# A change to a kernel

A Trainium2 kernel in Tile. Each change is traced through the code before it is run; then its result is given, and at the end why.

## The inputs

From the reference program:

~~~python
D_MODEL = 1024
BATCH = 1
SEQ = 256
DEPTH = 1
GRID_W = 64
CTX_LEN = 256
D_MIX = D_MODEL
D_POOL = D_MIX // 2
POOL_WINDOWS = (2, 4, 8, 16)
POOL_GW = D_POOL // len(POOL_WINDOWS)
D_ATTN = D_MIX - D_POOL
NA_HEADS = 8
NA_HEAD_DIM = D_ATTN // NA_HEADS
NA_KH_MAX = 8
NA_KW = 16
D_IN = D_POOL + 3 * D_ATTN
PEER_HEADS = 8
PEER_NKEYS = 128
PEER_N_EXPERTS = PEER_NKEYS * PEER_NKEYS
PEER_TOPK = 16
PEER_DKEY = 256
PEER_TOKEN_BLOCK = 128
N_MOD = 6
EPS = 1e-6
HG_HEADS = 8
HG_DK = 128
HG_DV = 128
HG_WIDTH = HG_HEADS * HG_DK
HG_VWIDTH = HG_HEADS * HG_DV
HG_CHUNK = 64
NSA_HEADS = 16
NSA_KV = 4
NSA_GROUP = NSA_HEADS // NSA_KV
NSA_DH = 64
NSA_WIDTH = NSA_HEADS * NSA_DH
NSA_KVW = NSA_KV * NSA_DH
CMP_LEN = 32
CMP_STRIDE = 16
CMP_HIDDEN = 256
SEL_BLOCK = 64
SEL_TOPK = 16
WINDOW = 512
Q_BLOCK = 64
ROPE_THETA = 500000.0
ROPE_DIM = NSA_DH // 4
D_FF = 4 * D_MODEL
PLE_DIM = 256
NEG = -1e30
N_IN = int(sum(IN_SIZES))
_drawn_inputs = setup_inputs
def setup_inputs(seed=0):
    out = dict(first_inputs(seed))
    for name, value in second_inputs(seed + 1).items():
        if name != "x":
            out[name + "_2"] = value
    return out
def setup_inputs(seed=0):
    import zlib
    import numpy as np
    out = dict(_drawn_inputs(seed))
    spreads = {}
    factors = {'ada_b': 3.403, 'norm1_g': 3.552, 'na_rpb': 8.0, 'cmp_pe_k_2': 8.0, 'norm2_g': 3.219}
    for name, (base, spread) in spreads.items():
        noise = np.random.default_rng([zlib.crc32(name.encode()), seed]).standard_normal(out[name].shape)
        drawn = base * np.exp(spread * noise) if base else spread * noise
        out[name] = jnp.asarray(drawn.astype(out[name].dtype))
    for name, factor in factors.items():
        out[name] = (out[name] * factor).astype(out[name].dtype)
    return out
~~~

## The kernel

This version passes the check below. Parts that the changes do not touch are left out, as marked.

~~~python
import math
from contextlib import ExitStack
import numpy as np
import concourse.bass as bass
import concourse.tile as tile
from concourse import mybir
from concourse.masks import make_identity
F32 = mybir.dt.float32
F32R = mybir.dt.float32r
BF16 = mybir.dt.bfloat16
U32 = mybir.dt.uint32
AF = mybir.ActivationFunctionType
ALU = mybir.AluOpType
AX = mybir.AxisListType
PSUM = bass.MemoryType.PSUM
EPS = 1e-6
NEG = -1e30
D = 1024
# ... lines 19 to 66 left out
def _layout(inputs):
    a = {k: np.asarray(v) for k, v in inputs.items()}
    I = _shape_constants()
    I["x"] = a["x"][0].reshape(2, 128, D)
    I["ctx"] = a["ctx"][0].reshape(2, 128, D)
# ... lines 72 to 74 left out
    I["ada_2"] = np.ascontiguousarray(a["ada_w"][0][:, 2048:].reshape(8, 128, 4, D).transpose(2, 0, 1, 3))
# ... lines 76 to 92 left out
    bias = np.where(inside[None], rpb[:, ro, co], np.float32(NEG))
    I["bias"] = np.ascontiguousarray(bias.reshape(8, 2, 128, T)).astype(np.float32)
# ... lines 95 to 99 left out
    I["final_g"] = a["final_g"].reshape(1, D)
# ... lines 101 to 133 left out
def _plan():
# ... lines 135 to 146 left out
    for h in range(8):
        if h == 4:
            p += [("w2_nq", 1, k) for k in range(4)]
        for i, w in enumerate(("w2_hq", "w2_hf")):
            p.append((w, h))
            if h < 2:
                p.append(("cw1_v", 2 * h + i))
# ... lines 154 to 159 left out
class Feed:
# ... lines 161 to 164 left out
    def fetch(self):
        while len(self.blocks) < min(len(self.keys), self.used + self.ahead):
# ... lines 167 to 169 left out
            self.blocks.append(w)
# ... lines 171 to 173 left out
    def next(self):
# ... lines 175 to 180 left out
class Engine:
# ... lines 182 to 191 left out
    def cost(self, op, out, args, kwargs):
# ... lines 193 to 201 left out
        at = sum(hasattr(x, "shape") for x in [kwargs.get("scale"), kwargs.get("bias"), *args[1:]])
# ... lines 203 to 215 left out
    def add(self, key):
        super().add(key)
        self.time[key] = self.net.done.get(self.net.who(), (0.0, ""))
class Net:
    def __init__(self, tc, I, out):
        self.tc, self.nc, self.I, self.out = tc, Engines(self, tc.nc), I, out
        self.plan = _plan()
        self.used = self.loaded = self.high = self.low = 0
        self.blocks = {}
        self.late = []
# ... lines 226 to 232 stand in the diff
        nc, tc = self.nc, self.tc
        self.es = es
        self.const = es.enter_context(tc.tile_pool(name="const", bufs=1))
        self.stream = es.enter_context(tc.tile_pool(name="stream", bufs=3))
        self.res = es.enter_context(tc.tile_pool(name="res", bufs=1))
        self.ident = self.const.tile([128, 128], F32, name="ident")
        make_identity(tc.nc, self.ident)
        self.identr = self.const.tile([128, 128], F32R, name="identr")
        tc.nc.scalar.activation(self.identr, self.ident, AF.Copy)
        self.nhalf = self.const.tile([128, 16], F32, name="nhalf")
# ... lines 243 to 248 left out
    def psum(self, es, name, npt=4, nacc=4):
        self.ps = es.enter_context(self.tc.tile_pool(name=name, bufs=4, space=PSUM, reuse_waits="tile"))
        self.npt, self.nacc, self.rings = npt, nacc, {}
    def acc(self, name):
        return self.ps.tile([128, 512], F32, name=name, tag="acc", bufs=self.nacc)
    def pt(self, name, hold=1):
        return self.ring(self.ps, [128, 512], name, "pt", self.npt, hold)
    def ring(self, pool, shape, name, tag, bufs, hold):
# ... lines 257 to 264 left out
        r.append((g, self.steps.get(g, 0) + 1 + hold))
        return pool.tile(shape, F32, name=name, tag=tag, bufs=bufs)
    def advance(self, g, force=False):
        self.running.append(g)
        self.steps.setdefault(g, 0)
        self.force.append(force)
        r = next(g, self)
# ... lines 272 to 283 left out
    def prepare(self, more=0, held=0):
# ... lines 285 to 298 left out
        while self.high < last(2 - held):
            wh = self.stream.tile([128, 1024], F32R, name="w_hi", tag="w_hi", bufs=3)
            self.running.append(("w", self.high))
            nc.scalar.activation(wh, self.blocks[self.high][0], AF.Copy)
            self.running.pop()
            self.blocks[self.high].append(wh)
# ... lines 305 to 307 left out
    def low_part(self, engine=None):
        w, wh = self.blocks[self.low]
        wl = self.stream.tile([128, 1024], F32R, name="w_lo", tag="w_lo", bufs=3)
        self.running.append(("w", self.low))
        if engine is None:
            there = self.done["w", self.low][0] + HOP
            by = lambda e, t: max(self.busy[e], there) + t
            engine = self.nc.gpsimd if by("pool", 2.3) < by("dve", 1.14) + self.offload else self.nc.vector
        engine.tensor_tensor(wl, w, wh.bitcast(F32), op=ALU.subtract)
        self.running.pop()
        self.blocks[self.low].append(wl)
# ... lines 319 to 330 left out
    def count(self, engine, cost):
        who = self.who()
        t, last = self.done.get(who, (0.0, engine))
        self.busy[engine] = max(self.busy[engine], t + (0.0 if last == engine else 0.33 if last == "pe" else HOP)) + cost
        self.done[who] = self.busy[engine], engine
# ... lines 336 to 339 left out
    def ready(self, *keys):
# ... lines 341 to 344 left out
        if not self.force[-1] and self.done[who][0] + HOP > self.busy["pe"] - self.margin:
# ... lines 346 to 352 left out
    def step(self, force=False):
        while self.wait and len(self.active) < self.depth:
            self.active.append(self.wait.pop(0))
        if not force and max(self.busy["dve"], self.busy["act"]) > self.busy["pe"] + self.backlog:
            return False
        self.active = [g for g in self.active if g not in self.ended]
        for g in list(self.active):
            if g in self.ended:
                continue
            if force or self.done[g][0] + HOP <= self.busy["pe"] - self.margin:
                if self.advance(g, force) != "blocked":
                    return True
        if force:
            assert self.wait, "nothing can go on"
            self.active.append(self.wait.pop(0))
# ... lines 368 to 373 left out
                self.step(True)
    def flush(self):
        late, self.late = self.late, []
        for f in late:
            self.running.append(f)
            self.done[f] = self.busy["pe"], "pe"
            f()
            self.running.pop()
    def apart(self, g):
        self.running.append(g)
# ... lines 384 to 390 stand in the diff
        if low():
            self.low_part()
        self.flush()
        while True:
            if low():
                self.low_part()
            if not self.step():
                break
    def split(self, hi, lo, x, scalar=False):
        if scalar:
# ... lines 401 to 403 left out
        self.nc.vector.tensor_tensor(lo, x, hi.bitcast(F32), op=ALU.subtract)
    def rstd(self, ss, n, name="rstd"):
        k = ss.shape[1]
        v = self.small.tile([128, k], F32, name="ms" + str(k), tag="ms" + str(k))
        self.nc.vector.tensor_scalar(v, ss, 1.0 / n, EPS, op0=ALU.mult, op1=ALU.add)
        r = self.small.tile([128, k], F32, name=name + str(k), tag="rstd" + str(k))
        self.nc.gpsimd.tensor_tensor(r, v, self.nhalf[:, :k], op=ALU.pow)
        return r
    def sumsq(self, pool, x, vector=False):
        nc = self.nc
        junk = pool.tile([128, D], F32, name="junk", tag="junk", bufs=1)[:, :x.shape[1]]
        ss = self.small.tile([128, 1], F32, name="ss", tag="ss")
# ... lines 416 to 420 left out
    def normed(self, pool, x, vector=True):
        nc = self.nc
        r = self.rstd(self.sumsq(pool, x), D)
        y = pool.tile([128, D], F32, name="normed", tag="normed", bufs=2)
# ... lines 425 to 429 left out
    def transposed(self, rows, k2):
        p = self.pt("tp")
        for s in range(2):
            kc = 2 * k2 + s
            for tt in range(2):
                self.nc.tensor.transpose(p[:, s * 256 + tt * 128:s * 256 + (tt + 1) * 128],
                                         rows[tt][:, kc * 128:(kc + 1) * 128], self.ident)
        return p
    def parts(self, hi, lo, p):
        self.nc.scalar.activation(hi, p, AF.Copy)
        self.nc.vector.tensor_tensor(lo, p, hi.bitcast(F32), op=ALU.subtract)
    def to_cols(self, pool, rows, hi, lo, scale=None, shift=None, k2s=range(4)):
        for k2 in k2s:
            p = self.transposed(rows, k2).rearrange("p (s t) -> p s t", s=2)
            kc = slice(2 * k2, 2 * k2 + 2)
# ... lines 445 to 447 left out
            if shift is None:
                list(self.scaled_parts(hi[:, kc], lo[:, kc], p, (2 * k2, 2 * k2 + 1), scale))
                continue
            xt = pool.tile([128, 2, T], F32, name="xt", tag="xt", bufs=2)
            for s in range(2):
                k = 2 * k2 + s
                self.nc.scalar.activation(xt[:, s], p[:, s], AF.Identity, scale=scale[:, k:k + 1], bias=shift[:, k:k + 1])
            self.split(hi[:, kc], lo[:, kc], xt)
    def scaled_parts(self, hi, lo, p, ks, scale):
# ... lines 457 to 459 left out
        for i, k in enumerate(ks):
            self.nc.vector.scalar_tensor_tensor(lo[:, i], p[:, i], scale[:, k:k + 1], hi.bitcast(F32)[:, i],
                                                op0=ALU.mult, op1=ALU.subtract)
    def to_cols_of(self, tt, rows, hi, lo, scale=None):
        nc = self.nc
        t = slice(tt * 128, tt * 128 + 128)
        for h in range(2):
            ks = slice(4 * h, 4 * h + 4)
            p = self.pt("tp").rearrange("p (i t) -> p i t", i=4)
            for i in range(4):
                kc = 4 * h + i
                nc.tensor.transpose(p[:, i], rows[:, kc * 128:(kc + 1) * 128], self.ident)
# ... lines 472 to 488 left out
    def gemm_rows(self, xh, xl, name, evac, at=(), nk2=4, tts=(0, 1), between=None, before=None, lead=None, last=False):
# ... lines 490 to 499 left out
        for k in ks:
# ... lines 501 to 503 left out
            if len(tts) > 2 and k[0] == nk2 - 1:
                for tt in tts:
                    for s in range(2):
                        product(k[0], s, tt, *ws[0][1:])
                    self.late.append(lambda tt=tt: evac(tt, accs[tt]))
# ... lines 509 to 514 left out
            else:
                for tt in tts:
# ... lines 517 to 525 left out
                    if k[-1] == nk2 - 1:
                        self.late.append(lambda tt=tt: evac(tt, accs[tt]))
            if between:
                between()
        if not last and len(tts) == 2:
            for tt in tts:
                self.late.append(lambda tt=tt: evac(tt, accs[tt]))
    def gemm_cols(self, xh, xl, name, at, n, evac):
# ... lines 534 to 540 left out
        self.late.append(lambda: evac(a))
# ... lines 542 to 545 left out
        nc.scalar.activation(th, cc, AF.Tanh, scale=0.5)
# ... lines 547 to 553 left out
    def mod_cols(self, pool, feed, c, out, beside=None):
        nc = self.nc
        acc = self.acc("mod")
        for k2 in range(4):
            w = feed.next()
# ... lines 559 to 564 left out
        def evac():
            r = pool.tile([128, 512], F32, name="modr", tag="gx", bufs=2)
            nc.scalar.activation(r, acc, AF.Copy)
            self.side(turn(r), first=True)
        def turn(r):
            p = self.pt("modt", 0)
            for i in range(4):
                nc.tensor.transpose(p[:, i * 128:(i + 1) * 128], r[:, i * 128:(i + 1) * 128], self.ident)
            nc.vector.tensor_tensor(out, p.rearrange("p (i m) -> p i m", m=128)[:, :, 0:128:64],
                                    self.adabc[:, 4 * c:4 * c + 4, None].to_broadcast([128, 4, 2]), op=ALU.add)
            self.marks.add(("mod", c))
            yield
        self.late.append(evac)
    def mod_beside(self, pool, feed, c, out):
        nc = self.nc
        a = pool.tile([128, 2, 512], F32, name="mbes", tag="ada")
        def turn():
            p = self.pt("mb", 0)
            for i in range(4):
                for v in range(2):
                    nc.tensor.matmul(p[:, 2 * i + v:2 * i + v + 1], a[:, v, i * 128:(i + 1) * 128], self.ones[:, :1],
                                     start=True, stop=True)
            nc.vector.tensor_tensor(out, p[:, :8].rearrange("p (i v) -> p i v", v=2),
                                    self.adabc[:, 4 * c:4 * c + 4, None].to_broadcast([128, 4, 2]), op=ALU.add)
            self.marks.add(("mod", c))
            yield
        def steps():
            for k2 in range(4):
                w = feed.next()
# ... lines 594 to 601 left out
                if k2 == 3:
                    self.side(turn())
# ... lines 604 to 606 left out
    def mod_steps(self, pool, feed, done, a=None):
# ... lines 608 to 610 left out
        if not given:
            if n > 1:
                self.until(("msum", n - 1))
            a = pool.tile([128, D], F32, name="msum", tag="msum", bufs=1)
        for kc in range(8):
            w = feed.next()
# ... lines 617 to 621 left out
            if kc == 7:
                if given:
                    self.late.append(lambda: done(a))
# ... lines 625 to 631 left out
    def mod_rows(self, dst, b, a):
        nc = self.nc
        for half in range(2):
            s = slice(half * 512, half * 512 + 512)
            p = self.pt("mr")
            nc.tensor.matmul(p, self.ones, a[:, s], start=True, stop=True)
            nc.vector.tensor_tensor(dst[half], p, b[half], op=ALU.add)
    def mod_col(self, out, chunk, a):
        nc = self.nc
        p = self.pt("mc")
# ... lines 642 to 644 left out
    def first(self):
        nc, I, tc = self.nc, self.I, self.tc
        self.hh = self.res.tile([128, 8, T], F32R, name="hh")
        self.hl = self.res.tile([128, 8, T], F32R, name="hl")
        self.g2 = self.res.tile([128, 8], F32, name="g2")
        with ExitStack() as es:
            self.psum(es, "ps1")
            self.small = es.enter_context(tc.tile_pool(name="small", bufs=4))
            pool = es.enter_context(tc.tile_pool(name="b1", bufs=1))
            self.modulation(pool)
            self.x = [self.res.tile([128, D], F32, name=f"x{t}") for t in range(2)]
            ctx = [pool.tile([128, D], F32, name=f"ctx{t}") for t in range(2)]
            n1 = self.load(pool, "n1", [128, 8], I["norm1"])
            n2 = self.load(pool, "n2", [128, 8], I["norm2"])
            big = pool.tile([128, 4, D], F32, name="ring", tag="khl")
            ring = [big[:, i] for i in range(4)]
            for t in ("mh", "ml"):
                r = pool.tile([128, 2, D], F32, name="ring2", tag=t)
                ring += [r[:, 0], r[:, 1]]
            keys = []
            for nt in MODS:
                for k in range(4):
                    keys.append(("ada_1", nt, k))
                    if (nt, k) in BESIDE:
                        keys.append(("ada_1", 1, BESIDE.index((nt, k))))
# ... lines 670 to 683 left out
            xn = [pool.tile([128, D], F32, name="normed", tag="normed", bufs=2) for _ in range(2)]
            def norms(rows, out):
                rs = [self.rstd(self.sumsq(pool, r), D) for r in rows]
# ... lines 687 to 690 left out
            def cols(h):
                c = slice(4 * h, 4 * h + 4)
# ... lines 693 to 695 left out
                for k2 in (2 * h, 2 * h + 1):
                    ps = [self.transposed(y, k2) for y in (xn, ctx)]
                    yield
                    xm = pool.tile([128, 2, 512], F32, name="xm", tag="pT", bufs=3)
                    for s in range(2):
                        kc = 2 * k2 + s
                        for i in range(2):
                            nc.scalar.activation(xm[:, s, i * T:(i + 1) * T], ps[i][:, s * T:(s + 1) * T], AF.Identity,
                                                 scale=s1[:, kc, i:i + 1], bias=sh1[:, kc, i:i + 1])
# ... lines 705 to 730 left out
            sh2 = self.sh2 = self.const.tile([128, 8], F32, name="sh2")
            sc2 = pool.tile([128, 8], F32, name="sc2")
            def rest(k2):
# ... lines 734 to 737 left out
                g1 = pool.tile([128, D], F32, name="g1", tag="ctx0")
                halved = lambda x: [x[:, :512], x[:, 512:]]
                gb = self.load(pool, "gb", [128, D], I["ada_b"][:, 2 * D:3 * D].to_broadcast([128, D]), tag="normed", bufs=2)
                feed = Feed(self, [("ada_2", c, k) for c in range(4) for k in range(8)],
                            lambda i: pool.tile([128, D], F32, name="w_ada", tag=("ctx1", "junk", "ada")[i % 3]), 2, nc.gpsimd)
                def mods():
                    yield from self.mod_steps(pool, feed, lambda a: self.mod_rows(halved(g1), halved(gb), a))
                    yield from self.mod_steps(pool, feed, lambda a: self.mod_col(sh2, 3, a))
# ... lines 746 to 752 left out
                self.tick, self.pause, self.next = step, 2.4, self.busy["pe"] + 2.4
# ... lines 754 to 760 left out
            px = pool.tile([128, 2, 512], F32, name="px", tag="normed", bufs=2)
            rows = pool.tile([128, 4, 2, 128], F32, name="rows", tag="normed", bufs=2)
# ... lines 763 to 766 left out
            self.keys0 = self.load(self.res, "keys0", [128, 2, 128], I["keys"][:, :2], nc.sync)
            bias, near = {}, {}
            def load_bias(h):
                for tt in range(2):
                    if h > 1:
                        self.until(("bias", h - 2, tt), lambda: near[h - 2, tt])
                    bias[h, tt] = self.load(pool, "bias", [128, T], I["bias"][h, tt], nc.sync, bufs=4)
            def pooled(g):
                p = self.pt("pool")
# ... lines 776 to 781 left out
                p = self.pt("pool2")
# ... lines 783 to 788 left out
            for b in range(4):
                if b == 3:
                    self.gemm_rows(xh, xl, "wi_pool", lambda tt, a: nc.scalar.activation(px[:, tt], a, AF.Copy))
                    self.flush()
                    self.side(*[pooled(g) for g in range(4)], first=True)
                for i in range(4 if b > 1 else 0):
                    k = 2 * b - 4 + i // 2, i % 2
                    self.until(("s", *k), lambda: near[k])
                qs = pool.tile([128, 2, T], F32R, name="qs", tag="qs", bufs=2)
                kh, kl = khl[:, b % 2, 0], khl[:, b % 2, 1]
                load_bias(2 * b)
                def ev_q(a, qs=qs):
                    nc.scalar.activation(qs[:, 0], a, AF.Copy, scale=0.125)
# ... lines 802 to 807 stand in the diff
                            near[k] = self.neighbours(pool, *k, qs, kh, kl, vr, rows[:, b], mh, ml, bias[k])
# ... lines 809 to 814 stand in the diff
            self.until(("msum", 1))
            s2 = self.s2 = self.const.tile([128, 8], F32, name="s2")
            for g in range(4):
                self.until(("pool", g))
            accs = [[self.acc("wo") for tt in range(2)] for n in range(2)]
            ss = [self.small.tile([128, 2], F32, name="ss2", tag="ss2") for tt in range(2)]
            def evac(n, tt):
                c = slice(n * 512, n * 512 + 512)
                t = pool.tile([128, 512], F32, name="gx", tag="gx", bufs=2)
                nc.vector.tensor_tensor(t, accs[n][tt], g1[:, c], op=ALU.mult)
                nc.vector.tensor_tensor(self.x[tt][:, c], self.x[tt][:, c], t, op=ALU.add)
            def square(n, tt):
                c = slice(n * 512, n * 512 + 512)
                t = pool.tile([128, 512], F32, name="sq", tag="gx", bufs=2)
                nc.scalar.activation(t, self.x[tt][:, c], AF.Square, accum_out=ss[tt][:, n:n + 1])
                if n == 1:
                    nc.vector.tensor_scalar(ss[tt][:, 0:1], ss[tt][:, 0:1], 1.0 / D, EPS, op0=ALU.mult, op1=ALU.add)
            def product(n, tt, k2, wh, wl):
                for s in range(2):
                    kc = 2 * k2 + s
                    c, w = slice(tt * 128, tt * 128 + 128), slice(s * 512, s * 512 + 512)
# ... lines 836 to 838 left out
            for k2 in range(3):
                for h in range(4 if k2 == 2 else 0):
                    self.until(("h", h))
                for n in range(2):
# ... lines 843 to 845 left out
                    if k2 == 2 and n == 0:
                        upto(3)
                        self.until(("msum", 3))
                        nc.vector.scalar_tensor_tensor(s2, sc2, 1.0, n2, op0=ALU.add, op1=ALU.mult)
            upto(4)
            self.tick = None
            self.drain()
            ws = [self.block("w_out", n, 3, held=n, more=-n) for n in range(2)]
            self.prepare(held=1)
            for n in range(2):
                product(n, 0, 3, *ws[n])
                evac(n, 0)
                square(n, 0)
            for n in range(2):
# ... lines 860 to 879 stand in the diff
                    k = 4 * h + i
                    if engine is nc.vector:
                        nc.vector.tensor_scalar(xt[:, i], p[:, i], s2[:, k:k + 1], sh2[:, k:k + 1], op0=ALU.mult, op1=ALU.add)
                    else:
                        nc.scalar.activation(xt[:, i], p[:, i], AF.Identity, scale=s2[:, k:k + 1], bias=sh2[:, k:k + 1])
                return xt
            def both(tt, h, xt, high):
                c = slice(tt * 128, tt * 128 + 128)
                hi, lo = [a[:, 4 * h:4 * h + 4, c] for a in (self.hh, self.hl)]
                if high is nc.vector:
                    nc.vector.tensor_copy(hi, xt)
                else:
                    nc.scalar.activation(hi, xt, AF.Copy)
                return lambda: nc.vector.tensor_tensor(lo, xt, hi.bitcast(F32), op=ALU.subtract)
# ... lines 894 to 902 stand in the diff
            xt = shift(ps[1], 1, nc.vector)
            low()
            self.low_part(nc.vector)
            both(0, 1, xt, nc.vector)()
            scale(1)
            a = self.acc("q0")[:, :256]
            for h in range(2):
                wh, wl = self.block("wq0", h, held=1 + h, more=-h)
# ... lines 911 to 918 stand in the diff
            for i in range(2):
# ... lines 920 to 927 stand in the diff
        nc.scalar.activation(y[:, 512:], self.x[tt][:, 512:], AF.Copy, scale=self.r2[tt])
    def neighbours(self, pool, h, tt, qs, kh, kl, vr, rows, mh, ml, bias):
        nc = self.nc
        b, e = h // 2, h % 2
        s = self.pt("s")
        r, t = slice(64 * e, 64 * e + 64), slice(tt * 128, tt * 128 + 128)
        self.mm3(s, qs[r, 0, t], qs[r, 1, t], kh[r], kl[r], True, True)
        self.marks.add(("s", h, tt))
        yield
        nc.vector.tensor_tensor(s[:, :T], s[:, :T], bias, op=ALU.add)
        self.marks.add(("bias", h, tt))
        m = self.ring(self.small, [128, 1], "m", "m", 4, 0)
        nc.vector.tensor_reduce(m, s, axis=AX.X, op=ALU.max, negate=True)
        pr = self.ring(pool, [128, 512], "pr", "pr", 3, 1)
        z = self.ring(self.small, [128, 1], "z", "z", 4, 2)
        nc.scalar.activation(pr, s, AF.Exp, bias=m, accum_out=z)
        yield
        p = self.pt("prT", 0)
        for kb in range(4):
            nc.tensor.transpose(p[:, kb * 128:(kb + 1) * 128], pr[:, kb * 128:(kb + 1) * 128], self.ident)
# ... lines 948 to 950 left out
        o = self.pt("o")[:, :64]
        for kb in range(4):
            nc.tensor.matmul(o, pT[:, kb], vr[kb][:, h * 64:h * 64 + 64], start=kb == 0, stop=kb == 3)
        rz = self.ring(self.small, [128, 1], "rz", "rz", 4, 1)
# ... lines 955 to 958 left out
        if e and tt:
            yield from self.ready(*[("r", 2 * b + i, t) for i in range(2) for t in range(2)])
            p = self.pt("oT")[:, :T]
            for t in range(2):
                nc.tensor.transpose(p[:, t * 128:(t + 1) * 128], rows[:, t], self.ident)
# ... lines 964 to 967 left out
    def peer(self):
        nc, I, tc = self.nc, self.I, self.tc
        with ExitStack() as es:
# ... lines 971 to 983 left out
            def queries():
                for b in [*range(2, 16), 0, 1]:
                    if b % 2 == 0:
                        qT = pool.tile([128, 2, T], F32, name="qT", tag="qT", bufs=2)
                    wh, wl = self.block("wq", b)
                    a = self.acc("gc")[:, :T]
                    for kc in range(8):
                        self.mm3(a, wh[:, kc * 128:(kc + 1) * 128], wl[:, kc * 128:(kc + 1) * 128],
                                 self.hh[:, kc], self.hl[:, kc], kc == 0, kc == 7)
# ... lines 993 to 995 left out
                    nc.scalar.activation(qT[:, b % 2], a, AF.Copy)
# ... lines 997 to 999 left out
                    ps = {tt: self.pt("sc") for tt in ((0, 1) if b > 1 else (1,))}
                    for tt, p in ps.items():
                        score(p, lambda i: qT[:, i, tt * 128:(tt + 1) * 128], b - 1)
                    yield
                    for tt, p in ps.items():
# ... lines 1005 to 1014 left out
            def topk(tt, h):
# ... lines 1016 to 1029 left out
                def experts(a, n, m):
                    s, bits = slice(a, a + n), m.bit_length() - 1
# ... lines 1032 to 1079 left out
                nc.vector.tensor_scalar(g, tv, tv[:, 0:1], None, op0=ALU.subtract)
# ... lines 1081 to 1088 left out
            def advance(budget, upto):
                st["budget"] = min(st["budget"], 0.0) + budget
                while st["budget"] > 0 and st["head"] <= min(upto, 15) and heads[st["head"]] in st["scored"]:
                    if st["topk"] is None:
                        st["topk"] = topk(*heads[st["head"]])
                    c = next(st["topk"], None)
# ... lines 1095 to 1098 left out
            def gather(upto):
                while st["gathered"] < min(256, upto):
# ... lines 1101 to 1104 left out
                    rows[i] = pool.tile([128, 2 * D], F32, name="uv", tag="uv", bufs=NB)
# ... lines 1106 to 1108 left out
            def token_rows(tt):
                xr[tt] = self.ps.tile([128, D], F32, name="xr", tag="xr", bufs=1)
                for k in range(8):
                    for part in (self.hh, self.hl):
                        nc.tensor.matmul(xr[tt][:, k * 128:(k + 1) * 128], part[:, k, tt * 128:tt * 128 + 128], self.identr,
                                         start=part is self.hh, stop=part is self.hl)
            macs, va = [], {}
            def dot(i):
                a, ga, c = [pool.tile([128, 1], F32, name=n, tag=n, bufs=4) for n in ("dots", "ga", "c")]
                nc.vector.scalar_tensor_tensor(rows[i][:, :D], rows[i][:, :D], 1.0, xr[i // 128], op0=ALU.mult, op1=ALU.mult, accum_out=a)
# ... lines 1119 to 1121 left out
                nc.scalar.activation(d, self.ident, AF.Copy, scale=c)
                macs.append((i, d))
            def add_up(lag=1):
                while len(macs) > lag:
                    i, d = macs.pop(0)
                    tt, j = divmod(i, 128)
                    if j == 0:
                        va[tt] = [self.acc(f"va{n}") if tt else self.ps.tile([128, 512], F32, name=f"va{n}", tag=f"va{n}", bufs=1)
                                  for n in range(2)]
                    for n in range(2):
                        nc.tensor.matmul(va[tt][n], d, rows[i][:, D + n * 512:D + n * 512 + 512], start=j == 0, stop=j == 127)
                    del rows[i]
            g2 = []
            def gate(h):
                if not g2:
                    g2.append(pool.tile([128, D], F32, name="g2r", tag="g2r"))
                p = self.pt("g2")
                for k in range(4):
                    d = pool.tile([128, 128], F32, name="diag", tag="diag", bufs=6)
                    nc.scalar.activation(d, self.ident, AF.Copy, scale=self.g2[:, 4 * h + k:4 * h + k + 1])
                    nc.tensor.matmul(p[:, k * 128:(k + 1) * 128], self.ones, d, start=True, stop=True)
                yield
                nc.scalar.activation(g2[0][:, 512 * h:512 * h + 512], p, AF.Copy)
            def v_end(tt, n):
                c = slice(n * 512, n * 512 + 512)
                t = pool.tile([128, 512], F32, name="vg", tag="vg", bufs=1)
                nc.vector.tensor_tensor(t, va[tt][n], g2[0][:, c], op=ALU.mult)
# ... lines 1149 to 1162 stand in the diff
            while st["head"] < 1:
                advance(0.1, 0)
            cols = self.to_cols_of(0, self.x[0], self.hh, self.hl, self.fp)
            gates = [gate(h) for h in range(2)]
            after = {114 + 2 * i: lambda i=i: next(gates[i // 2], None) for i in range(4)}
            after |= {129: lambda: v_end(0, 0), 130: lambda: v_end(0, 1)}
            after |= {i: lambda: next(cols, None) for i in (132, 134, 136)}
            for i in range(256):
                while 16 * st["head"] < min(256, i + NB):
                    if heads[st["head"]] not in st["scored"]:
                        next(q)
                    advance(0.1, 15)
                gather(i + NB)
                if i == 128:
                    assert next(q, None) is None
# ... lines 1178 to 1180 left out
                for _ in range(2 if i < 8 else i % 8 < 7):
                    next(q, None)
# ... lines 1183 to 1187 left out
            t = max(self.busy.values())
            self.busy, self.ahead = dict.fromkeys(self.busy, t), None
# ... lines 1190 to 1193 left out
        nc.scalar.activation(out, x, AF.Tanh, scale=0.5)
        nc.vector.tensor_scalar(out, out, 0.5, 0.5, op0=ALU.mult, op1=ALU.add)
    def second(self):
        nc, tc, I = self.nc, self.tc, self.I
        self.small = self.es.enter_context(self.tc.tile_pool(name="small2", bufs=4, reuse_waits="tile"))
        self.marks = Marks(self)
        self.psum(self.es, "ps2")
        with ExitStack() as es:
# ... lines 1202 to 1209 left out
            with tc.tile_pool(name="nsa", bufs=1, reuse_waits="tile") as pool:
                fg = pool.tile([128, D], F32, name="fg", tag="nT", bufs=4)
                self.prepare(1)
                def lead():
                    nc.sync.dma_start(fg, I["final_g"].to_broadcast([128, D]))
                    list(self.to_cols_of(1, self.x[1], self.hh, self.hl, self.fp))
                    self.side(*[self.scales(pool, t, fg) for t in range(2)], *[self.scale_row(pool, t) for t in range(2)])
                compress = self.nsa_in(pool, lead)
                for h in range(8):
                    if h == 4:
                        self.queries(pool, 1)
                    self.gemm_cols(self.hh, self.hl, "w2_hq", h, T, lambda a, h=h: self.hgrn_q(pool, h, a))
                    next(compress, None)
                    self.gemm_cols(self.hh, self.hl, "w2_hf", h, T, lambda a, h=h: self.hgrn_f(pool, h, a))
                    next(compress, None)
                for n in range(2):
# ... lines 1226 to 1228 left out
                    self.gemm_rows(self.hh, self.hl, "w2_hi", ev, at=(n,))
# ... lines 1230 to 1232 left out
    def scales(self, pool, t, fg):
        nc = self.nc
        x = self.x[t]
        junk = pool.tile([128, D], F32, name="junk", tag="nT", bufs=4)
        s0, s1 = [self.small.tile([128, 1], F32, name=n, tag=n) for n in ("sc0", "sc1")]
        nc.scalar.activation(junk, x, AF.Square, accum_out=s0)
        r = self.rstd(s0, D)
# ... lines 1240 to 1245 left out
        u = self.rstd(s1, D)
# ... lines 1247 to 1251 left out
        nc.scalar.activation(x, x, AF.Copy, scale=r)
        self.marks.add(("R", t))
    def scale_row(self, pool, t):
# ... lines 1255 to 1257 left out
        nc.vector.tensor_scalar(d, self.ident, self.R[:, t:t + 1], None, op0=ALU.mult)
        yield
        p = self.pt("RT")
# ... lines 1261 to 1264 left out
    def hgrn_q(self, pool, h, a):
# ... lines 1266 to 1269 left out
        self.late.append(lambda: nc.vector.scalar_tensor_tensor(self.hq[:, h], self.hq[:, h], 1.0, z, op0=ALU.add, op1=ALU.mult))
    def hgrn_f(self, pool, h, a):
# ... lines 1272 to 1275 left out
        self.late.append(lambda: nc.vector.tensor_scalar(self.hf[:, h], self.hf[:, h], self.lc[:, h:h + 1],
                                                         self.lb[:, h:h + 1], op0=ALU.mult, op1=ALU.add))
    def rope_rows(self, pool, x, tt, n):
# ... lines 1279 to 1284 left out
        nc.vector.tensor_tensor(a, ts[0], ts[1], op=ALU.subtract)
        nc.vector.tensor_tensor(b, ts[2], ts[3], op=ALU.add)
    def nsa_in(self, pool, lead):
        nc, I = self.nc, self.I
        consts = []
        def const(name, shape, src):
            consts.append((pool.tile(shape, F32, name=name, tag=name), src))
# ... lines 1292 to 1302 left out
        def first():
# ... lines 1304 to 1306 left out
            nc.gpsimd.tensor_copy(self.identb, self.ident)
            lead()
        flat = {k: pool.tile([128, 16, 2, 64], F32R, name="flat" + k, tag="qT", bufs=2) for k in "kv"}
# ... lines 1310 to 1315 left out
        def kv0(tt, a):
# ... lines 1317 to 1320 left out
            def turn():
                for q in range(2):
                    p = self.pt("x2t")
                    for i in range(4):
                        nc.tensor.transpose(p[:, i * 128:(i + 1) * 128], r[:, 4 * q + i].rearrange("p a d -> p (a d)"),
                                            self.ident)
                    yield
                    pv = p.rearrange("p (g t) -> p g t", g=4)
                    x2 = X2["kv"[q]]
                    nc.scalar.activation(x2[:64, :, tt * 128:(tt + 1) * 128], pv[:64], AF.Copy)
                    if tt == 0:
                        nc.scalar.activation(x2[64:, :, 0:127], pv[64:, :, 1:], AF.Copy)
                    else:
                        nc.scalar.activation(x2[64:, :, 127:255], pv[64:], AF.Copy)
                self.marks.add(("x2", tt))
                if tt == 1:
                    yield from self.ready(("x2", 0))
                    for k in "kv":
                        yield
                        xv = X2[k].rearrange("p g (n r) -> p r g n", r=16)
                        f = pool.tile([128, 16, 4, 16], F32, name="flat", tag="nT", bufs=4)
                        nc.vector.memset(f[:, :, :, 15:], 0.0)
                        for c in range(2):
                            nc.vector.tensor_tensor(f[:, 8 * c:8 * c + 8, :, :15], xv[:, 0:16:2, :, c:c + 15],
                                                    pe[k][:, 8 * c:8 * c + 8, None, None].to_broadcast([128, 8, 4, 15]),
                                                    op=ALU.add)
                        yield
                        fv = f.rearrange("p c g n -> p c (g n)")
                        nc.scalar.activation(flat[k][:, :, 0], fv, AF.Copy)
                        nc.vector.tensor_tensor(flat[k][:, :, 1], fv, flat[k].bitcast(F32)[:, :, 0], op=ALU.subtract)
                        self.marks.add(("flat", k))
            self.side(turn())
        def kv_rot(br):
            def evac(tt, a):
# ... lines 1355 to 1360 left out
                def turn():
                    self.rope_rows(pool, r, tt, 4)
                    yield
                    rh = pool.tile([128, 4, 2, 64], F32R, name="krh", tag="nP1", bufs=3)
                    rl = pool.tile([128, 4, 2, 64], F32R, name="krl", tag="vbd", bufs=2)
                    self.split(rh, rl, r[:, :, None, :].to_broadcast([128, 4, 2, 64]))
                    for src, dst in ((rh, self.kh), (rl, self.kl)):
                        yield
                        p = self.pt("krt", 0)
                        for g in range(4):
                            nc.tensor.transpose(p[:, g * 128:(g + 1) * 128],
                                                src.bitcast(F32)[:, g].rearrange("p a d -> p (a d)"), self.ident)
                        nc.scalar.activation(dst[:, :, br, tt * 128:(tt + 1) * 128],
                                             p.rearrange("p (g t) -> p g t", g=4), AF.Copy)
                    self.marks.add(("k", br, tt))
                self.side(turn())
# ... lines 1377 to 1380 left out
        def compress(k):
            self.until(("flat", k))
            hp = self.acc("hid")[:, :256]
            for c4 in range(4):
                wh, wl = self.block("cw1_" + k, c4)
                for s in range(4):
                    c = 4 * c4 + s
                    w = slice(s * 256, s * 256 + 256)
# ... lines 1389 to 1393 left out
                if c4 == 3:
                    self.late.append(lambda: self.side(hidden(k, hp), first=True))
                yield
        def hidden(k, hp):
# ... lines 1398 to 1400 left out
            p = self.pt("hidT")
            for hb in range(2):
                nc.tensor.transpose(p[:, hb * 128:(hb + 1) * 128], r[:, hb * 128:(hb + 1) * 128], self.ident)
# ... lines 1404 to 1417 left out
            if k == "k":
                yield
                p = self.pt("kc")
# ... lines 1421 to 1427 left out
        def gates(a):
# ... lines 1429 to 1432 left out
            def turn():
                self.sigmoid(z, z)
                yield
                p = self.pt("gtt")
                for tt in range(2):
                    nc.tensor.transpose(p[:, tt * 128:(tt + 1) * 128], z[:, tt * 128:(tt + 1) * 128], self.ident)
                yield
                nc.scalar.activation(self.gt.rearrange("p t b h -> p t (b h)"),
                                     p.rearrange("p (t m) -> p t m", m=128)[:, :2, :48], AF.Copy)
                self.marks.add("gates")
            self.side(turn())
        self.hid = hid
        self.gemm_rows(self.hh, self.hl, "w2_kv", kv0, at=(0,), lead=first)
        self.gemm_rows(self.hh, self.hl, "w2_kv", kv_rot(0), at=(1,))
        self.gemm_rows(self.hh, self.hl, "w2_kv", kv_rot(1), at=(2,))
        self.gemm_cols(self.hh, self.hl, "w2_ng", None, T, gates)
        ck = compress("k")
        self.queries(pool, 0, between=lambda: next(ck))
        self.depth, self.margin, self.backlog, self.offload = SIDE_B
        return compress("v")
    def queries(self, pool, hf, between=None):
# ... lines 1454 to 1456 left out
        qT = pool.tile([128, 8, T], F32R, name="qT", tag="qT", bufs=2)
        def evac(tt, a):
            r = pool.tile([128, 8, 64], F32, name="qr", tag="qr", bufs=2)
            nc.scalar.activation(r, a.rearrange("p (h d) -> p h d", h=8), AF.Copy, scale=self.R8[:, tt:tt + 1])
            def turn():
                p = self.pt("qut", 0)
                for pr in range(4):
                    nc.tensor.transpose(p[:, pr * 128:(pr + 1) * 128],
                                        r[:, 2 * pr:2 * pr + 2].rearrange("p a d -> p (a d)"), self.ident)
                nc.scalar.activation(qTu[:, :, tt * 128:(tt + 1) * 128], p.rearrange("p (h t) -> p h t", h=4), AF.Copy)
                self.marks.add(("qu", hf, tt))
                yield
                self.rope_rows(pool, r, tt, 8)
                yield
                self.split(qs[tt][:, :, 0], qs[tt][:, :, 1], r)
                for q in range(2):
                    yield
                    p = self.pt("qst", 0)
                    for i in range(4):
                        nc.tensor.transpose(p[:, i * 128:(i + 1) * 128],
                                            qs[tt].bitcast(F32)[:, 4 * q + i].rearrange("p a d -> p (a d)"), self.ident)
                    nc.scalar.activation(qT[:, 4 * q:4 * q + 4, tt * 128:(tt + 1) * 128],
                                         p.rearrange("p (h t) -> p h t", h=4), AF.Copy)
                self.marks.add(("q", hf, tt))
            self.side(turn())
            if tt == 1:
# ... lines 1483 to 1487 left out
                for pr in range(4):
                    pTs = [pool.tile([128, 2, 2, T], F32, name="nT", tag="nT", bufs=4) for _ in range(2)]
                    for e in range(2):
                        for t in range(2):
                            self.side(self.head(pool, hf, pr, e, t, qT, pTs, vbd, pcT))
        self.gemm_rows(self.hh, self.hl, "w2_nq", evac, at=(hf,), between=between)
    def cmp_values(self, pool, hf, hid, vbd):
# ... lines 1495 to 1500 left out
        p = self.pt("vc")
# ... lines 1502 to 1508 left out
    def cmp_scores(self, pool, hf, tt, qTu, pcT):
        nc = self.nc
        yield from self.ready(("qu", hf, tt), ("cmp", "k"), "gates")
        p = self.pt("sc")
# ... lines 1513 to 1519 left out
        m = self.small.tile([128, 8], F32, name="cm", tag="cm")
        nc.vector.tensor_reduce(m, pc, axis=AX.X, op=ALU.max)
        nc.vector.tensor_tensor(pc, pc, m[:, :, None].to_broadcast([128, 8, 16]), op=ALU.subtract)
        nc.scalar.activation(pc, pc, AF.Exp)
        yield
        z = self.small.tile([128, 8], F32, name="cz", tag="cz")
# ... lines 1526 to 1531 left out
        p = self.pt("pct", 0)
        nc.tensor.transpose(p[:, :128], pc.rearrange("p h n -> p (h n)"), self.ident)
        nc.scalar.activation(pcT[:, tt * 128:(tt + 1) * 128], p[:, :128], AF.Copy)
        self.marks.add(("pc", hf, tt))
    def head(self, pool, hf, pr, e, tt, qT, pTs, vbd, pcT):
# ... lines 1537 to 1542 left out
        s = self.pt("s")[:, :2 * n]
        sv = s.rearrange("p (b s) -> p b s", b=2)
        q = qT[:, h, tt * 128:(tt + 1) * 128]
# ... lines 1546 to 1549 left out
        m = self.ring(self.small, [128, 2], "nm", "nm", 4, 0)
        nc.vector.tensor_reduce(m, sv, axis=AX.X, op=ALU.max, negate=True)
        z = self.ring(self.small, [128, 2], "nz", "nz", 4, 1)
        P = self.ring(pool, [128, 2, n], "nP", f"nP{tt}", 3, 2)
        for b in range(2):
            nc.scalar.activation(P[:, b], sv[:, b], AF.Exp, bias=m[:, b:b + 1], accum_out=z[:, b:b + 1])
# ... lines 1556 to 1561 left out
        p = self.pt("nPt", 0)
        for b in range(2):
            for sb in range(tt + 1):
                i = b * (tt + 1) + sb
                nc.tensor.transpose(p[:, i * 128:(i + 1) * 128], P[:, b, sb * 128:(sb + 1) * 128], self.ident)
# ... lines 1567 to 1573 left out
        o = self.pt("no")[:, :T]
# ... lines 1575 to 1583 left out
    def lower(self):
# ... lines 1585 to 1590 left out
        nc.vector.tensor_tensor(lg, lg, m[:, None, :].to_broadcast([128, 2, 8]), op=ALU.subtract)
# ... lines 1592 to 1598 left out
    def hgrn(self, pool, hb, lev, hg, ks, A2s):
        nc = self.nc
        hs = slice(2 * hb, 2 * hb + 2)
        f, q = self.hf[:, hs], self.hq[:, hs]
        k = ks[:, hb]
        nc.scalar.activation(k, f, AF.Copy, scale=-1.0, bias=1.0)
# ... lines 1605 to 1607 left out
        lo, hi = slice(0, 128), slice(128, 256)
        p = self.pt("hA")
        for i in range(2):
            for b in range(2):
                s = slice(b * 128, b * 128 + 128)
# ... lines 1613 to 1616 left out
        for L in range(1, 9):
# ... lines 1618 to 1633 left out
            p = self.pt("hA")
# ... lines 1635 to 1652 left out
        for tt in range(2):
            o = self.pt("ho")
# ... lines 1655 to 1662 left out
            ss = self.small.tile([128, 2], F32, name="hss", tag="hss")
# ... lines 1664 to 1674 left out
    def gained(self, pool, g, ss, rows, n, tt, a, eps=EPS, out=None):
        nc = self.nc
        c = [slice(i * 512, i * 512 + 512) for i in range(2)]
# ... lines 1678 to 1700 left out
    def sums(self, name):
        return [self.small.tile([128, 2], F32, name=name, tag=name) for tt in range(2)]
    def merge(self):
        nc, I = self.nc, self.I
        with self.tc.tile_pool(name="merge", bufs=1) as pool:
# ... lines 1706 to 1766 left out
    def mlp(self):
        nc, I = self.nc, self.I
        with self.tc.tile_pool(name="mlp", bufs=1) as pool:
# ... lines 1770 to 1850 left out
~~~

## The check

Each version is built for the chip and then run in the instruction-level simulator with its race detector on. The run must end, and the outputs must be finite and agree with the reference within bounds. A version can fail by a data race, a semaphore race, a deadlock, NaN or inf, wrong values, a read of memory that it has not written, or a refusal by the build. The simulator fills memory that was never written with NaN and refuses most reads of bytes that still belong to an earlier tile. Tile gives a tile its slot at its first write; tiles of one tag take their slots in the order in which the code first writes them, while other ready work may be reordered; a deadlock over slots is found when the kernel is built.

## Change 1, to the kernel above

~~~diff
--- before.py
+++ after.py
@@ -226,7 +226,7 @@
         self.busy, self.done, self.dma = dict(pe=0.0, dve=0.0, act=0.0, pool=0.0), {}, 0.0
         self.nsums = 0
         self.wait, self.active, self.marks, self.ahead = [], [], Marks(self), None
-        self.tick, self.pause, self.next = None, 0.0, 0.0
+        self.tick, self.pause, self.next, self.hold = None, 0.0, 0.0, False
         self.rings, self.running, self.steps, self.ended = {}, [], {}, set()
         self.depth, self.margin, self.backlog, self.offload, self.force = 4, 0.4, 2.5, -9.0, [False]
     def setup(self, es):
@@ -384,7 +384,7 @@
         next(g, None)
         self.running.pop()
     def pump(self):
-        if self.tick and self.busy["pe"] >= self.next:
+        if self.tick and not self.hold and self.busy["pe"] >= self.next:
             self.next = self.busy["pe"] + self.pause
             self.tick()
         low = lambda: self.low < min(self.used + 2, self.high) and self.done["w", self.low][0] + HOP <= self.busy["pe"]
@@ -802,6 +802,7 @@
                     nc.vector.scalar_tensor_tensor(qs[:, 1], a, 0.125, qs.bitcast(F32)[:, 0], op0=ALU.mult, op1=ALU.subtract)
                 def ev_k(a, qs=qs, kh=kh, kl=kl, b=b):
                     self.parts(kh, kl, a)
+                    self.hold = False
                     for e in range(2):
                         for tt in range(2):
                             k = 2 * b + e, tt
@@ -809,6 +810,7 @@
                             self.side(near[k])
                 self.gemm_cols(xh, xl, "wi_q", b, T, ev_q)
                 load_bias(2 * b + 1)
+                self.hold = True
                 self.gemm_cols(xh, xl, "wi_k", b, 512, ev_k)
             self.flush()
             upto(1)
@@ -860,20 +862,12 @@
                 product(n, 1, 3, *ws[n])
             self.prepare(-1)
             self.r2 = [self.small.tile([128, 1], F32, name="gr", tag="gr") for t in range(2)]
-            y = [pool.tile([128, D], F32, name="normed", tag="normed", bufs=2) for t in range(2)]
+            y = pool.tile([128, D], F32, name="normed", tag="normed", bufs=2)
+            self.cols2 = s2, sh2
             def scale(tt):
                 v = self.small.tile([128, 1], F32, name="gv", tag="gv")
                 nc.vector.scalar_tensor_tensor(v, ss[tt][:, 1:2], 1.0 / D, ss[tt][:, 0:1], op0=ALU.mult, op1=ALU.add)
                 nc.gpsimd.tensor_tensor(self.r2[tt], v, self.nhalf[:, :1], op=ALU.pow)
-            def turn(tt):
-                ps = []
-                for h in range(2):
-                    p = self.pt("tp").rearrange("p (i t) -> p i t", i=4)
-                    for i in range(4):
-                        k = 4 * h + i
-                        nc.tensor.transpose(p[:, i], y[tt][:, k * 128:(k + 1) * 128], self.ident)
-                    ps.append(p)
-                return ps
             def shift(p, h, engine):
                 xt = pool.tile([128, 4, 128], F32, name="xt", tag="pr", bufs=3)
                 for i in range(4):
@@ -894,9 +888,9 @@
             scale(0)
             evac(0, 1)
             square(0, 1)
-            self.normed_by(y[0], 0)
+            self.normed_by(y, 0)
             evac(1, 1)
-            ps = turn(0)
+            ps = self.turn8(y)
             xt = shift(ps[0], 0, nc.scalar)
             low = both(0, 0, xt, nc.scalar)
             square(1, 1)
@@ -911,8 +905,6 @@
                 for i in range(4):
                     k, c = 4 * h + i, slice(i * 256, i * 256 + 256)
                     self.mm3(a, self.hh[:, k, :128], self.hl[:, k, :128], wh[:, c], wl[:, c], k == 0, k == 7)
-            self.normed_by(y[1], 1)
-            ps = turn(1)
             q = pool.tile([128, 256], F32, name="q0", tag="gx", bufs=2)
             nc.scalar.activation(q, a, AF.Copy)
             p = self.pt("q0t")
@@ -920,8 +912,15 @@
                 nc.tensor.transpose(p[:, i * 128:(i + 1) * 128], q[:, i * 128:(i + 1) * 128], self.ident)
             self.q0T = self.res.tile([128, 2, 128], F32, name="q0T")
             nc.scalar.activation(self.q0T, p[:, :256].rearrange("p (i t) -> p i t", i=2), AF.Copy)
-            for h in range(2):
-                both(1, h, shift(ps[h], h, nc.vector), nc.vector)()
+    def turn8(self, y):
+        ps = []
+        for h in range(2):
+            p = self.pt("tp").rearrange("p (i t) -> p i t", i=4)
+            for i in range(4):
+                k = 4 * h + i
+                self.nc.tensor.transpose(p[:, i], y[:, k * 128:(k + 1) * 128], self.ident)
+            ps.append(p)
+        return ps
     def normed_by(self, y, tt):
         nc = self.nc
         nc.vector.tensor_scalar(y[:, :512], self.x[tt][:, :512], self.r2[tt], None, op0=ALU.mult)
@@ -1149,14 +1148,29 @@
                 nc.vector.tensor_tensor(self.x[tt][:, c], self.x[tt][:, c], t, op=ALU.add)
             self.offload = -99.0
             self.ahead = pool, 6, self.loaded
+            s2, sh2 = self.cols2
             sc0 = self.res.tile([128, 256], F32, name="sc0")
             p = self.pt("sc")
             score(p, lambda i: self.q0T[:, i], 0, self.keys0)
             nc.scalar.activation(sc0, p[:, :256], AF.Copy)
             st["scored"].add((0, 0))
+            y = pool.tile([128, D], F32, name="y1", tag="g2r")
+            self.normed_by(y, 1)
+            ps = self.turn8(y)
+            xts = []
+            for h in range(2):
+                xt = pool.tile([128, 4, 128], F32, name="xt", tag=("vg", "qT")[h], bufs=1 + h)
+                for i in range(4):
+                    k = 4 * h + i
+                    nc.scalar.activation(xt[:, i], ps[h][:, i], AF.Identity, scale=s2[:, k:k + 1], bias=sh2[:, k:k + 1])
+                nc.scalar.activation(self.hh[:, 4 * h:4 * h + 4, 128:], xt, AF.Copy)
+                xts.append(xt)
             q = queries()
             while st["gathered"] < 8:
                 advance(0.1, 0)
+            for h in range(2):
+                c = slice(4 * h, 4 * h + 4)
+                nc.vector.tensor_tensor(self.hl[:, c, 128:], xts[h], self.hh.bitcast(F32)[:, c, 128:], op=ALU.subtract)
             token_rows(0)
             for _ in range(4):
                 next(q)
~~~

### Trace

1. The hunks in the diff's order.
- `__init__` gains `self.hold = False`.
- `pump` calls `self.tick()` only when `not self.hold`.
- `ev_k` clears `hold`, and the b loop sets it before `gemm_cols(..., "wi_k", ...)`.
- In `first`, `y` becomes one [128, 1024] tile of tag `normed`, `self.cols2 = s2, sh2` is stored, and the local `turn` becomes the method `turn8`.
- The tt=1 half of `normed_by`, its transposes and its `both(1, h, ...)` writes leave `first`.
- In `peer`, `y1` (tag `g2r`), two PSUM tiles from `turn8`, and two `xt` tiles (tags `vg` and `qT`) appear. They write `hh[:, :, 128:]` and later `hl[:, :, 128:]`.

2. Can `hold` block work for ever? At b=0, `hold` turns True and `wi_k` is issued. `self.late.append(lambda: evac(a))` queues `ev_k`, and a later `self.flush()` runs it, which clears `hold`. Until then the tick test in `pump` fails, so ticks are skipped. At b=3 the explicit `self.flush()` follows the loop, before `upto(1)`. `hold` changes where modulation products are placed, and `upto(3)` and `upto(4)` still pull them. This closes on the unconditional flush.

3. Does the single `y` of tag `normed` break the tag's order in `first`? The tag has two slots, and `gb`, `px` and `rows` used it earlier. One write fewer asks for one slot fewer. `turn8(y)` reads `y` after `normed_by(y, 0)`. The q0 product reads only `self.hh[:, k, :128]` and `self.hl[:, k, :128]`, the tt=0 columns that `both(0, 0, ...)` and `both(0, 1, ...)` write. Removing the tt=1 writes leaves no printed reader in `first` without data.

4. Who writes `hh[..., 128:]` before its first reader in `peer`? `score(p, lambda i: self.q0T[:, i], 0, self.keys0)` reads `q0T`, not `hh`. The new ScalarE copies write h=0 as kc 0..3 and h=1 as kc 4..7, partitions 0..127, columns 128..255. `queries()` is a generator, so `q = queries()` issues nothing. `token_rows(0)` reads columns 0..127. The first `next(q)` follows the two `hl` subtractions and reads all T columns. The order in the code gives both halves a writer.

5. Shapes and engines. `xt` [128, 4, 128] is 512 fp32, 2048 bytes, as are `vg` [128, 512] and `qT` [128, 2, 256]. `bufs=1 + h` gives 1 for `vg` and 2 for `qT`, matching the printed uses. `y1` is 4096 bytes, like `g2r`. No tag grows. ScalarE reads PSUM and writes SBUF, and VectorE subtracts SBUF from SBUF; both are legal.

6. Slot order of the new tags. The last reader of `xts[0]` is the h=0 subtraction, before `v_end` at step 129. The last reader of `xts[1]` is the h=1 subtraction, before queries writes `qT`. The last readers of `y1` are the transposes, before `gate` writes `g2r` at about step 114. No cycle arises between these tiles.

7. PSUM. The printed tags in `peer` are `xr` [128, 1024] fp32, two banks; `va0` and `va1`, two banks; and `acc` and `pt` from the other four. The arguments of its `psum` call are left out. Even with two `pt` slots, `sc` is read by the `sc0` activation before the second `tp`, and then `ps[0]` and `ps[1]` hold two slots until their own reads. This closes for that split.

8. Inputs of the moved arithmetic. `self.x[1]` is in `self.res`, and no printed line changes it between `evac(1, 1)` and the new call. `s2` and `sh2` come from `self.const.tile(...)`, which `setup` opens on the outer stack. `self.ident` is in `const` as well. These four live on.

9. The remaining input is `self.r2[1]`, read by `normed_by(y, 1)` as `op0=ALU.mult` over the first 512 columns and as `scale=self.r2[tt]` over the last 512. Its allocation is `self.r2 = [self.small.tile([128, 1], F32, name="gr", tag="gr") for t in range(2)]`. At that point `self.small` is `es.enter_context(tc.tile_pool(name="small", bufs=4))`, inside `with ExitStack() as es:` of `first`. That stack closes when `first` ends. `peer` opens a separate `ExitStack`, and keeping the handle `self.r2` does not keep the pool open.

10. Was this lifetime already exceeded before? The old `self.normed_by(y[1], 1)` stood inside `first`, with `small` open. The new call is the only printed read of `r2` from `peer`, so the passing order gives it no cover.

11. What follows from the late read? A tile's release depends on every accessor. For `gr[1]` the accessors now include the VectorE multiply and the ScalarE copy in `peer`. The space of `small` and `b1` is what the pools of `peer` take over; the large `uv` tiles, 8192 bytes per partition for each of NB, and `y1` come from there. A tile of `peer` over the old range needs the release of the old range first.

12. Followed by hand: the multiply writes `y1[:, :512]`, a tile of the later pool, and reads `gr[1]`, a tile of the closed one. If `y1`'s pool waits for `small`, the write of `y1` waits for the release of `gr[1]`, and that release waits for this same instruction. Earlier instructions in `peer` (gather indices and top-k scratch tiles) would join the wait too. The order cannot be satisfied. If the release were placed at the pool's end without the late readers, the same read would reach bytes handed to another tile. The pool-opening lines of `peer` are left out, so the exact overlap is not printed.

13. Weighing. Hold, tag order, PSUM slots and the `hh`/`hl` writes all close. The fault that stands is `r2[1]` outliving its pool. It does not depend on timing. With releases that follow all accessors, it appears first as a cycle over space when the kernel is built; a stale read or a refusal is the alternative form. The forecast is a deadlock.

Verdict before the run: it deadlocks (chance of passing: 17 in 100).

### Result

The version deadlocked.

~~~text
DeadlockException: Deadlock detected!
  line 1861, in kernel: with tile.TileContext(nc) as tc:
~~~

## Trying a fix

Steps 9 to 12 found it: `DeadlockException`, raised at `with tile.TileContext(nc) as tc:`, fits `self.r2[1]`, read by `normed_by(y, 1)` after `small` closed. The message names no tile. A repair must keep that scale alive; `const` does, as for `s2`. The other printed inputs outlive `first`.

~~~diff
--- before.py
+++ after.py
@@ -862,5 +862,5 @@
                 product(n, 1, 3, *ws[n])
             self.prepare(-1)
-            self.r2 = [self.small.tile([128, 1], F32, name="gr", tag="gr") for t in range(2)]
+            self.r2 = [pool_r.tile([128, 1], F32, name="gr", tag="gr") for pool_r in (self.small, self.const)]
             y = pool.tile([128, D], F32, name="normed", tag="normed", bufs=2)
             self.cols2 = s2, sh2
~~~

`r2[0]` is used only inside `first` and may stay in `small`; `r2[1]` now lives in `const`, open on the outer stack, so no tile of `peer` waits for a release behind its late read. The cost is one padded [128, 1] tile for the whole kernel, so a full memory could refuse it. The left-out pool lines of `peer` could hide a second wait on `g2r`, `vg` or `qT`. Both weigh less than the cured lifetime. Chance of passing: 80 in 100.

The patched version passed the check.

The run confirms that `r2[1]` in `const` removes the deadlock; the patch cures the fault and keeps every hunk, giving up only a padded [128, 1] tile of space. The patched version was not run on a chip. No run tested a hunk alone. That `r2[0]` "is used only inside `first`" holds for the printed lines; the left-out ones were guessed at.

## Why change 1 failed

The deciding rule is Tile's: a tile is released after all its accessors, and space taken over from it waits for that release. A late read must therefore not stand behind, or be, an instruction that needs that space. Which tile of `peer` waits is not shown; `y1` or an earlier one is likely. Before the change, `self.normed_by(y[1], 1)` ran inside `first`, with `small` still open.

On a chip. The build stops while the instructions are being ordered, so no program exists and nothing reaches a chip.

The trace in hindsight. Steps 9 to 12 decided it. Step 12 rested on the left-out pool lines of `peer`, so which tile waits stays a guess. Its sentence on earlier instructions does not hold for the printed code: every printed call of `advance` and `gather` in `peer` stands after `self.normed_by(y, 1)`, so the gather indices and top-k scratch tiles come later there. Step 11 took for granted that the pools of `peer` lie over `small` and `b1`; the passing run, which moved only the lifetime of `gr[1]`, supports this for the cycle. Step 7 supposed a split of the left-out `psum` call. How many ticks the hold of step 2 skips rests on left-out lines of `gemm_cols`, which decide how often `pump` runs while `hold` is set. The patched version keeps the other hunks together, so in the simulator their combination passes: `hold`, the tag order, the PSUM slots, the reused tags and the moved `hh` and `hl` writes. None of them was tested alone.

To carry over. When a change moves a read or a write to later code, check which pool, and which `ExitStack`, owns each operand, including small ones kept under `self`; here a [128, 1] tile read after its pool had closed deadlocked the build.
